# A change to a kernel

A Trainium2 kernel in raw Bass. Each change is traced through the code before it is run; then its result is given, and at the end why.

## The inputs

From the reference program:

~~~python
D_MODEL = 1024
BATCH = 1
SEQ = 256
DEPTH = 1
HEAD_DIM = 64
SCALE = HEAD_DIM ** -0.5
NSA_HEADS = 8
NSA_GROUPS = 2
NSA_HPG = NSA_HEADS // NSA_GROUPS
CMP_LEN = 32
CMP_STRIDE = 16
CMP_HIDDEN = 128
SEL_BLOCK = 64
SEL_TOPN = 8
WINDOW = 256
WIN_QBLOCK = 128
MOBA_HEADS = 4
MOBA_BLOCK = 256
MOBA_TOPK = 3
MEM_LEN = 256
MEM_HEADS = 4
GATHER_QCHUNK = 32
N_BRANCHES = 3
D_FF = -(-8 * D_MODEL // (3 * 256)) * 256
REL_BUCKETS = 32
REL_MAX_DIST = 128
N_BIAS_HEADS = NSA_HEADS + MOBA_HEADS
RMS_EPS = 1e-6
NEG_INF = -1e30
FORCE_SCORE = 1e4
NSA_Q_W = NSA_HEADS * HEAD_DIM
NSA_KV_W = NSA_GROUPS * HEAD_DIM
NSA_GATE_W = NSA_HEADS * 3
MOBA_W = MOBA_HEADS * HEAD_DIM
MEM_W = MEM_HEADS * HEAD_DIM
SPLIT_SIZES = (NSA_Q_W,) + (NSA_KV_W,) * 6 + (NSA_GATE_W,) + (MOBA_W,) * 3 + (MEM_W,) + (D_MODEL,) * N_BRANCHES
IN_WIDTH = sum(SPLIT_SIZES)
kernel_name = 'hybrid_nsa_moba_memory_block'
_drawn_inputs = setup_inputs
def setup_inputs(seed: int = 0) -> dict:
    key = jax.random.key(seed)
    ks = jax.random.split(key, 24)
    def nrm(k, shape, scale):
        return jax.random.normal(k, shape, jnp.float32) * scale
    def gain(k):
        return 1.0 + 0.05 * jax.random.normal(k, (DEPTH, D_MODEL), jnp.float32)
    return {
        'x': nrm(ks[0], (BATCH, SEQ, D_MODEL), 1.0),
        'mem': nrm(ks[1], (BATCH, MEM_LEN, D_MODEL), 1.0),
        'rel_bias': nrm(ks[2], (REL_BUCKETS, N_BIAS_HEADS), 0.1),
        'pre_mix_g': gain(ks[3]),
        'mem_norm_g': gain(ks[4]),
        'post_mix_g': gain(ks[5]),
        'w_in': nrm(ks[6], (DEPTH, D_MODEL, IN_WIDTH), D_MODEL ** -0.5),
        'cmp_pos_k': nrm(ks[7], (DEPTH, CMP_LEN, HEAD_DIM), 0.02),
        'cmp_w1_k': nrm(ks[8], (DEPTH, CMP_LEN * HEAD_DIM, CMP_HIDDEN), (CMP_LEN * HEAD_DIM) ** -0.5),
        'cmp_w2_k': nrm(ks[9], (DEPTH, CMP_HIDDEN, HEAD_DIM), CMP_HIDDEN ** -0.5),
        'cmp_pos_v': nrm(ks[10], (DEPTH, CMP_LEN, HEAD_DIM), 0.02),
        'cmp_w1_v': nrm(ks[11], (DEPTH, CMP_LEN * HEAD_DIM, CMP_HIDDEN), (CMP_LEN * HEAD_DIM) ** -0.5),
        'cmp_w2_v': nrm(ks[12], (DEPTH, CMP_HIDDEN, HEAD_DIM), CMP_HIDDEN ** -0.5),
        'w_mem_kv': nrm(ks[13], (DEPTH, D_MODEL, 2 * MEM_W), D_MODEL ** -0.5),
        'w_nsa_o': nrm(ks[14], (DEPTH, NSA_Q_W, D_MODEL), NSA_Q_W ** -0.5),
        'w_moba_o': nrm(ks[15], (DEPTH, MOBA_W, D_MODEL), MOBA_W ** -0.5),
        'w_mem_o': nrm(ks[16], (DEPTH, MEM_W, D_MODEL), MEM_W ** -0.5),
        'w_mix_out': nrm(ks[17], (DEPTH, D_MODEL, D_MODEL), D_MODEL ** -0.5),
        'pre_ffn_g': gain(ks[18]),
        'post_ffn_g': gain(ks[19]),
        'w_ffn_gate': nrm(ks[20], (DEPTH, D_MODEL, D_FF), D_MODEL ** -0.5),
        'w_ffn_up': nrm(ks[21], (DEPTH, D_MODEL, D_FF), D_MODEL ** -0.5),
        'w_ffn_down': nrm(ks[22], (DEPTH, D_FF, D_MODEL), D_FF ** -0.5),
    }
def setup_inputs(seed=0):
    import zlib
    import numpy as np
    out = dict(_drawn_inputs(seed))
    spreads = {}
    factors = {'mem_norm_g': 2.885, 'cmp_pos_k': 64.0, 'cmp_pos_v': 14.984, 'rel_bias': 3.505}
    for name, (base, spread) in spreads.items():
        noise = np.random.default_rng([zlib.crc32(name.encode()), seed]).standard_normal(out[name].shape)
        drawn = base * np.exp(spread * noise) if base else spread * noise
        out[name] = __import__('jax').numpy.asarray(drawn.astype(out[name].dtype))
    for name, factor in factors.items():
        out[name] = (out[name] * factor).astype(out[name].dtype)
    return out
~~~

## The kernel

This version passes the check below. Parts that the changes do not touch are left out, as marked.

~~~python
from contextlib import ExitStack
import concourse.bass as bass
from concourse import mybir
F32 = mybir.dt.float32
F32R = mybir.dt.float32r
ALU = mybir.AluOpType
ACT = mybir.ActivationFunctionType
AX = mybir.AxisListType.X
P = 128
SEQ = 256
TILES = SEQ // P
D = 1024
KD = D // P
HD = 64
SCALE = HD ** -0.5
NSA_H, GROUPS, HPG = 8, 2, 4
MOBA_H, MEM_H = 4, 4
BIAS_H = NSA_H + MOBA_H
CMP_LEN, CMP_STRIDE, CMP_HID = 32, 16, 128
NCMP = (SEQ - CMP_LEN) // CMP_STRIDE + 1
PAIRS = CMP_LEN // 2
# ... lines 22 to 26 left out
C_Q, C_KC, C_VC, C_KS, C_VS, C_KW, C_VW, C_GN = 0, 512, 640, 768, 896, 1024, 1152, 1280
C_QM, C_KM, C_VM, C_QX, C_GATES = 1304, 1560, 1816, 2072, 2328
ATT_W = C_GATES
SLICE = 512
ATT_TAIL = ATT_W - 4 * SLICE
RAW, SUBS = 4, 4
# ... lines 33 to 35 left out
U_GU, U_DOWN = 32, 54
UNITS = U_DOWN + 2 * KF // 4
V_GATE, V_MOBA, V_GATE_MEM, V_MEM, V_NSA, V_MIX, V_GU, V_DOWN = 24, 40, 42, 50, 52, 56, 2 * U_GU, 2 * U_DOWN
# ... lines 39 to 49 stand in the diff
        jobs.append(("moba", m, Q_MOBA + m, K_MOBA + m, NSA_H + m))
    for m in range(MEM_H):
        jobs.append(("mem", m, Q_MEM + m, K_MEM + m, None))
    for h in range(NSA_H):
        for kind, first in (("sel", K_SEL), ("win", K_WIN)):
# ... lines 55 to 65 left out
def build_layer(nc, a, out, g_scratch):
# ... lines 67 to 69 left out
    gxt, memt = a["gx"], a["memt"].rearrange("(k p) n -> p k n", p=P)
# ... lines 71 to 73 left out
    w_in, w_memkv = rows("w_in"), rows("w_mem_kv")
    w_nsa, w_moba, w_mem, w_mix = rows("w_nsa_o"), rows("w_moba_o"), rows("w_mem_o"), rows("w_mix_out")
    w_gate, w_up, w_down = rows("w_ffn_gate"), rows("w_ffn_up"), rows("w_ffn_down")
    with ExitStack() as ctx:
        def sb(name, shape, dt=F32, stack=ctx):
            return stack.enter_context(nc.sbuf_tensor(name, shape, dt))
        def psum(name, shape):
            return ctx.enter_context(nc.psum_tensor(name, shape, F32))
        def sem(name):
            return ctx.enter_context(nc.semaphore(name))
        raw = sb("raw", [P, RAW, 4, SLICE])
        wh = sb("wh", [P, SUBS, 2, SLICE], F32R)
        wl = sb("wl", [P, SUBS, 2, SLICE], F32R)
        xh = sb("xh", [P, KD, SEQ], F32R)
        with ExitStack() as early:
            gx = sb("gx", [P, G_ROOM + KD * SEQ], F32, early)
# ... lines 90 to 96 stand in the diff
        part = sb("part", [P, 2, 2, TILES])
        rstd = sb("rstd", [P, 8, TILES])
        small = sb("small", [P, 40])
        with ExitStack() as s:
            memh = sb("memh", [P, KD, SEQ], F32R, s)
            with ExitStack() as early:
                memt0 = sb("memt0", [P, KD, SEQ], F32, early)
            meml = sb("meml", [P, KD, SEQ], F32R, s)
            mems = sb("mems", [P, TILES, D], F32, s)
        gates = sb("gates", [P, TILES, 3 * D])
        with ExitStack() as s:
            w1 = sb("w1", [P, 2, PAIRS, CMP_HID], F32, s)
# ... lines 109 to 111 left out
        with ExitStack() as s:
# ... lines 113 to 122 left out
            with ExitStack() as early:
                rel = sb("rel", [BUCKETS, BIAS_H], F32, early)
# ... lines 125 to 138 stand in the diff
            w2v = sb("w2v", [CMP_HID, HD], F32, s)
            ckeys = sb("ckeys", [P, GROUPS, 2, 16], F32R, s)
# ... lines 141 to 154 left out
        acc = psum("acc", [P, 2, TILES, 512])
        sbank = psum("sbank", [P, 2, 512])
        ptb = psum("ptb", [P, 512])
        ob = psum("ob", [P, 512])
        quad = [sbank[:, 0], sbank[:, 1], ptb[:], ob[:]]
        loaded = [sem(f"loaded{i}") for i in range(RAW)]
        hi_done = sem("hi_done")
        lo_done = sem("lo_done")
        mm_done = sem("mm_done")
# ... lines 164 to 172 stand in the diff
        zeroed = sem("zeroed")
        dve_c = sem("dve_c")
        ssq_done, root_done, rstd_done = sem("ssq_done"), sem("root_done"), sem("rstd_done")
        tp_done, th_done, tl_done = sem("tp_done"), sem("th_done"), sem("tl_done")
        eps_set, bias_row = sem("eps_set"), sem("bias_row")
# ... lines 178 to 184 stand in the diff
        oh_done, ol_done = sem("oh_done"), sem("ol_done")
        silu_done, prod_done, at_done, ah_done, al_done = (sem("silu_done"), sem("prod_done"), sem("at_done"),
                                                           sem("ah_done"), sem("al_done"))
        y_done, m_done = sem("y_done"), sem("m_done")
        x1_done, fin_done = [sem("x1_done0"), sem("x1_done1")], [sem("fin_done0"), sem("fin_done1")]
        sq_done, sum_done, scaled = sem("sq_done"), sem("sum_done"), sem("scaled")
# ... lines 191 to 199 left out
        def stacked(beta, side):
            kind, first, step, second = QK_BATCHES[beta]
            h0 = first + second * side
            return slice(h0, h0 + step + 1, step)
        def qk_bank(beta):
            bank = ob[:] if beta == QK_LAST else sbank[:, beta % 2]
            return bank.rearrange("p (a n) -> p a n", a=2)
        def half_rows(side):
            return slice(HD * side, HD * side + HD)
        def pair_queries(dst, src):
            return (dst.rearrange("p (i g d) -> p g i d", g=GROUPS, i=HPG),
                    src.rearrange("p (g i d) -> p g i d", g=GROUPS, i=HPG))
        @block.sync
        def _(sp):
# ... lines 214 to 220 stand in the diff
                    sp.dma_start(dst, src).then_inc(loaded[slot], 32 // len(parts))
            def plain(u, src, k0, c0, w=SLICE):
                unit(u, u % RAW, [(raw[:, u % RAW, :, 0:w], src[:, k0:k0 + 4, c0:c0 + w])])
            def x_columns(k0, k1):
# ... lines 225 to 234 stand in the diff
            def projection(b):
# ... lines 236 to 289 left out
        def _(pool):
            nc.gpsimd.dma_start(rel[:], a["rel_bias"]).then_inc(biasd, 16)
            nc.gpsimd.dma_start(onehot[:], a["onehot"]).then_inc(biasd, 16)
            nc.gpsimd.dma_start(const0[:], a["const0"]).then_inc(constd, 16)
            nc.gpsimd.dma_start(post[:], a["post"]).then_inc(posd, 16)
            nc.gpsimd.memset(klo[:].bitcast(F32), 0.0).then_inc(zeroed, 1)
# ... lines 296 to 322 stand in the diff
            for t, seen in ((0, 7), (1, NCMP)):
                src = tb[:, 0:NSA_H, 96 + P * t:97 + P * t]
# ... lines 325 to 345 left out
            def residual(t):
# ... lines 347 to 351 left out
                nc.gpsimd.tensor_tensor(xs[:, t, SLICE:D], xs[:, t, SLICE:D], y, ALU.add).then_inc(x1_done[1], 1)
            pool.wait_ge(xsd, 16)
            for t in range(TILES):
                residual(t)
# ... lines 356 to 364 stand in the diff
                act.wait_ge(loaded[slot], first_load)
                if not (isinstance(v, int) and v < SUBS):
# ... lines 367 to 375 stand in the diff
                    u = v // 2
                    hi(v, u % RAW, v % 2, width(v), 32 * (u // RAW + 1))
                    split[0] += 1
# ... lines 379 to 383 left out
            def round_hi(r, j):
                act.wait_ge(tp_done, 4 * (r - 2) + j + 1)
                bank = quad[j]
                if r == 3:
                    t, k0 = j // 2, 4 * (j % 2)
# ... lines 389 to 394 left out
                for kk in range(2):
                    k = 2 * j + kk
# ... lines 397 to 418 stand in the diff
            act.wait_ge(xd, 16)
            act.wait_ge(eps_set, 1)
# ... lines 421 to 423 left out
            def evac_cols(b):
# ... lines 425 to 428 left out
                if b == B_MEMKV:
                    dst, i, w = kvm[:, 0, :], 0, SLICE
                else:
                    w, c = width(v_last), pat_col(SLICE * min(b, B_MEMKV))
                    dst, i = pat[:, 0, c:c + w], 1
                src = acc[:, b % 2, 0, 0:w]
                if b == B_ATT:
                    dst, src = pair_queries(dst, src)
                nc.scalar.activation(dst, src, ACT.Copy, scale=rstd[:, i, 0:1]).then_inc(ev[0], 1)
            def high_qk(beta):
                act.wait_ge(qk_pe, beta + 1)
                bank = qk_bank(beta)
                for side in range(2):
                    heads = stacked(beta, side)
                    if QK_BATCHES[beta][0] == "q":
                        ins = nc.scalar.activation(qst[half_rows(side), heads, :], bank[half_rows(side)], ACT.Copy)
                    else:
                        for dst_side in range(2):
# ... lines 447 to 457 stand in the diff
            for k in range(4):
# ... lines 459 to 474 left out
            act.wait_ge(ev[1], B_ATT + 3)
# ... lines 476 to 488 stand in the diff
                    act.wait_ge(ev[t], b)
# ... lines 490 to 503 left out
            for n in range(JOBS + 2):
# ... lines 505 to 508 left out
                if n < JOBS:
                    kind = jobs[n][0]
                    act.wait_ge(x_done, n + 1)
                    src = sbank if kind == "mem" else sx
# ... lines 513 to 607 left out
        @block.vector
# ... lines 609 to 621 stand in the diff
                    lo(v, v // 2 % RAW, v % 2, width(v))
                    split[0] += 1
            chain = [0]
            def link(ins):
                chain[0] += 1
                ins.then_inc(dve_c, 1)
                dve.wait_ge(dve_c, chain[0])
# ... lines 629 to 633 left out
            def round_lo(r, j):
                dve.wait_ge(th_done, 4 * (r - 2) + j + 1)
                bank = quad[j]
                if r == 3:
                    t, k0 = j // 2, 4 * (j % 2)
                    for kk in range(4):
                        k = k0 + kk
                        ins = nc.vector.scalar_tensor_tensor(xl[:, k, P * t:P * t + P], bank[:, P * kk:P * kk + P],
# ... lines 642 to 645 left out
                for kk in range(2):
                    k = 2 * j + kk
                    ins = nc.vector.scalar_tensor_tensor(xl[:, k, :], bank[:, 256 * kk:256 * kk + 256], 0.5,
                                                         xh[:, k, :].bitcast(F32), ALU.mult, ALU.subtract)
                ins.then_inc(tl_done, 1)
            def x_lo(k):
                dve.wait_ge(xh_done, k + 1)
                nc.vector.scalar_tensor_tensor(xl[:, k], xt0[:, k], gcol[:, KD + k:KD + k + 1], xh[:, k].bitcast(F32),
                                               ALU.mult, ALU.subtract).then_inc(xl_done, 1)
            def mem_lo(k):
                dve.wait_ge(memh_done, k + 1)
                nc.vector.scalar_tensor_tensor(meml[:, k], memt0[:, k], gcol[:, k:k + 1], memh[:, k].bitcast(F32),
                                               ALU.mult, ALU.subtract).then_inc(meml_done, 1)
# ... lines 659 to 672 stand in the diff
            nc.vector.memset(grow[:, 0:MASK_W], MASKED / SCALE)
            nc.vector.memset(grow[:, MASK_W + SEQ:G_W], 0.0).then_inc(grow_done, 1)
            def squares_of(i, src, t):
                nc.vector.tensor_tensor_reduce(out=src[:, t], in0=src[:, t], in1=src[:, t], scale=1.0, scalar=0.0, op0=ALU.mult,
                                               op1=ALU.add, accum_out=ssq[:, i, t:t + 1]).then_inc(ssq_done, 1)
# ... lines 678 to 684 left out
            def evac_cols(b):
# ... lines 686 to 688 left out
                if b == B_MEMKV:
                    dst, i, w = kvm[:, 1, :], 0, SLICE
                else:
                    w, c = width(v_last), pat_col(SLICE * min(b, B_MEMKV))
                    dst, i = pat[:, 1, c:c + w], 1
                src = acc[:, b % 2, 1, 0:w]
                if b == B_ATT:
                    dst, src = pair_queries(dst, src)
                nc.vector.tensor_scalar(dst, src, rstd[:, i, 1:2], None, ALU.mult).then_inc(ev[1], 1)
            def low_qk(beta):
# ... lines 699 to 706 stand in the diff
                    rows = half_rows(side)
                    heads = stacked(beta, side)
                    if QK_BATCHES[beta][0] == "q":
                        high, dst = qst[rows, heads, :], qst[half_rows(1 - side), heads, :]
                    else:
                        high, dst = khh[rows, heads, :], klo[rows, heads, :]
                    ins = nc.vector.tensor_tensor(dst, bank[rows], high.bitcast(F32), ALU.subtract)
                ins.then_inc(qk_ev[beta % 2], 1)
            evac_cols(0)
            evac_cols(1)
# ... lines 717 to 730 stand in the diff
            evac_cols(3)
            lo_to(19)
# ... lines 733 to 738 left out
            low_qk(5)
            dve.wait_ge(cmp_act, 1)
# ... lines 741 to 750 stand in the diff
            dve.wait_ge(cmp_act, 2)
            link(nc.vector.scalar_tensor_tensor(hx[:, 2, :], hx[:, 2, :], 1.0, hx[:, 0, :], ALU.add, ALU.mult))
            nc.vector.tensor_scalar(hidk[:], hx[:, 2, 0:2 * NCMP], 0.5, None, ALU.mult)
            dve.wait_ge(zeroed, 4)
            for i in range(HPG):
                ins = nc.vector.tensor_scalar(hidv[:, :, i, 0:NCMP],
                                              hx[:, 2, 2 * NCMP:4 * NCMP].rearrange("p (g c) -> p g c", g=GROUPS),
# ... lines 758 to 764 stand in the diff
                link(nc.vector.tensor_copy(ckeys[half_rows(g), g, 0, 0:NCMP], keys))
                nc.vector.tensor_tensor(ckeys[half_rows(g), g, 1, 0:NCMP], keys, ckeys[half_rows(g), g, 0, 0:NCMP].bitcast(F32),
                                        ALU.subtract)
            dve.wait_ge(zeroed, 5)
# ... lines 769 to 771 left out
            ins.then_inc(cmp_dve, 1)
            low_qk(6)
            evac_cols(5)
# ... lines 775 to 781 stand in the diff
                for g, bank in enumerate((ob, ptb)):
                    hs = slice(HPG * g, HPG * g + HPG)
                    products = bank[:, 0:2 * P].rearrange("p (t h a c) -> p a t h c", t=2, h=HPG, a=2)
                    ins = nc.vector.tensor_tensor(xc[:, :, hs, 0:NCMP], products[:, half, :, :, 0:NCMP],
# ... lines 786 to 807 left out
            for n in range(JOBS + 2):
# ... lines 809 to 842 left out
                if n == CMP_SLOT - 2:
# ... lines 844 to 848 left out
                    for t in range(TILES):
                        f8 = cst[:, 3, NSA_H * t:NSA_H * t + NSA_H]
                        ins = nc.vector.scalar_tensor_tensor(
# ... lines 852 to 946 left out
        def _(pe):
            def product(bank, h, l, k, t, slot, s, w, first, last):
                c = slice(P * t, P * t + P)
                nc.tensor.matmul(bank[:, 0:w], h[:, k, c], wh[:, slot, s, 0:w], start=first, stop=False)
# ... lines 951 to 957 stand in the diff
                                      first and s == 0, last and s == 1)
                    if t == 0 and last:
                        ins.then_inc(acc0_done, 1)
                ins.then_inc(mm_done, 1)
            def free_acc(b):
                if b < 2:
# ... lines 964 to 994 stand in the diff
                            ins = product(acc[:, b % 2, t], h, l, k0 + 2 * i + s, t, v % SUBS, s, SLICE,
                                          first and i == 0 and s == 0, i == subs - 1 and s == 1)
                        if t == 1:
                            ins.then_inc(mm_done, 1)
# ... lines 999 to 1002 left out
            def transpose_bank(r, j, src):
                bank = quad[j]
                if r == 3:
                    t, k0 = j // 2, 4 * (j % 2)
# ... lines 1007 to 1010 left out
                for kk in range(2):
                    for t in range(TILES):
                        ins = nc.tensor.transpose(bank[:, 256 * kk + P * t:256 * kk + P * t + P],
                                                  src[:, t, P * (2 * j + kk):P * (2 * j + kk) + P], ident)
                ins.then_inc(tp_done, 1)
# ... lines 1016 to 1023 stand in the diff
                for t in range(TILES):
                    pe.wait_ge(ev[t], blocks_ready)
                if beta >= 2:
# ... lines 1027 to 1034 stand in the diff
                ins.then_inc(qk_pe, 1)
# ... lines 1036 to 1053 stand in the diff
                                           start=True, stop=True)
                ins.then_inc(cmp_pe, 1)
            def logits(dst, q, t, high, low):
                cols = slice(P * t, P * t + P)
# ... lines 1058 to 1082 stand in the diff
            def scores(n):
                kind, _h, q, k, _bh = jobs[n]
                if n == 0:
                    pe.wait_ge(qk_ev[1], 3)
                    pe.wait_ge(qk_ev[0], 4)
# ... lines 1088 to 1093 left out
            def turn(n):
                kind = jobs[n][0]
                pe.wait_ge(p_done, n + 1)
# ... lines 1097 to 1103 stand in the diff
                ins.then_inc(t_done, 1)
            def values(n):
# ... lines 1106 to 1112 left out
                dst = ob[HD * (h % 2):HD * (h % 2) + HD]
# ... lines 1114 to 1128 left out
                nc.tensor.matmul(dst[:, c0:256], v[1], pts[:, n % 2, 256:512 - c0], start=False, stop=ends).then_inc(pv_done, 1)
            for n in range(JOBS + 2):
# ... lines 1131 to 1137 stand in the diff
                            ins = nc.tensor.transpose(ptb[:, 256 * g + P * t:256 * g + P * t + P],
                                                      pcz[:, t, g].rearrange("p i c -> p (i c)"), ident)
# ... lines 1140 to 1224 left out
NAMES = ["x", "mem", "rel_bias", "pre_mix_g", "mem_norm_g", "post_mix_g", "w_in", "cmp_pos_k", "cmp_w1_k", "cmp_w2_k",
         "cmp_pos_v", "cmp_w1_v", "cmp_w2_v", "w_mem_kv", "w_nsa_o", "w_moba_o", "w_mem_o", "w_mix_out",
         "pre_ffn_g", "post_ffn_g", "w_ffn_gate", "w_ffn_up", "w_ffn_down"]
def kernel(**inputs):
# ... lines 1229 to 1232 left out
    arrays = {f"in_{n}": np.ascontiguousarray(inputs[n]) for n in NAMES}
# ... lines 1234 to 1246 stand in the diff
    build_layer(nc, a, out, g_scratch)
    r = run_bass_kernel_spmd(nc, [arrays], core_ids=[0])
    return r.results[0]["out_0"]
~~~

## The check

Each version is built for the chip and then run in the instruction-level simulator with its race detector on. The run must end, and the outputs must be finite and agree with the reference within bounds. A version can fail by a data race, a semaphore race, a deadlock, NaN or inf, wrong values, a read of memory that it has not written, or a refusal by the build. The simulator fills memory that was never written with NaN and refuses most reads of bytes that still belong to an earlier tile.

## Change 1, to the kernel above

~~~diff
--- before.py
+++ after.py
@@ -39,11 +39,13 @@
 JOBS = 24
 Q_NSA, Q_MOBA, Q_MEM, Q_HEADS = 0, 8, 12, 16
 K_MEM, K_SEL, K_WIN, K_MOBA, K_HEADS = 0, 4, 6, 8, 12
-QK_BATCHES = [("q", Q_NSA, 1, 4), ("q", Q_NSA + 2, 1, 4), ("compress", 0, 0, 0), ("k", K_SEL, 2, 1),
+QK_BATCHES = [("compress", 0, 0, 0), ("q", Q_NSA, 1, 4), ("q", Q_NSA + 2, 1, 4), ("k", K_SEL, 2, 1),
               ("q", Q_MOBA, 2, 1), ("k", K_MOBA, 2, 1), ("k", K_MEM, 2, 1), ("q", Q_MEM, 2, 1)]
-QK_COMPRESS, QK_LAST = 2, 7
+QK_COMPRESS, QK_LAST = 0, 7
 G_W, MASK_W = 384, 127
-G_ROOM = 32
+G_ROOM = 64
+PIECES = 8
+CMP_W, CMP_ZERO, CMP_POS = 32, 30, 31
 def job_plan():
     jobs = []
     for m in range(MOBA_H):
@@ -90,7 +92,8 @@
         sb("gains", [P, G_ROOM])
         xl = sb("xl", [P, KD, SEQ], F32R)
         gcol, xt0 = gx[:, 0:3 * KD], gx[:, G_ROOM:].rearrange("p (k n) -> p k n", k=KD)
-        const0 = sb("const0", [P, P + TILES])
+        const0 = sb("const0", [P, P + TILES + GROUPS * NCMP])
+        add_groups = const0[:, P + TILES:]
         ident, row_any = const0[:, 0:P], const0[:, P:P + TILES]
         eps = sb("eps", [P, 1])
         ssq = sb("ssq", [P, 8, TILES])
@@ -125,14 +128,15 @@
                 onehot = sb("onehot", [BUCKETS, SEQ], F32, early)
                 grow = sb("grow", [BIAS_H, G_W], F32, early)
             with ExitStack() as early:
-                kvc = sb("kvc", [P, 2, SEQ], F32, early)
+                sums = sb("sums", [P, 2, CMP_HID], F32, early)
                 hx = sb("hx", [P, 3, 4 * NCMP], F32, early)
                 hidk = sb("hidk", [P, GROUPS * NCMP], F32, early)
+                sb("above_grow", [P, 192], F32, early)
                 hidv = sb("hidv", [P, GROUPS, HPG, 32], F32, early)
-                gcmp = sb("gcmp", [P, 2, PAIRS, GROUPS * NCMP], F32, early)
+                gcmp = sb("gcmp", [P, 2, PAIRS, CMP_W], F32, early)
             sx = sb("sx", [P, 2, 512], F32, s)
             pts = sb("pts", [P, 2, 512], F32, s)
-            post = sb("post", [P, 2, CMP_LEN], F32, s)
+            post = sb("post", [P, 2, PAIRS], F32, s)
             c_km = C_KM - SLICE
             pcz = pat[:, :, c_km:c_km + GROUPS * HPG * 32].rearrange("p t (g i c) -> p t g i c", g=GROUPS, i=HPG)
             w2k = sb("w2k", [CMP_HID, 2, HD], F32, s)
@@ -164,9 +168,9 @@
         acc0_done = sem("acc0_done")
         ev = [sem("ev0"), sem("ev1")]
         xd, xsd, memd, memtd = sem("xd"), sem("xsd"), sem("memd"), sem("memtd")
-        xtd = [sem(f"xtd{i}") for i in range(4)]
+        xtd = [sem(f"xtd{i}") for i in range(5)]
         constd = sem("constd")
-        sub0d = [sem(f"sub0d{i}") for i in range(2)]
+        sub0d, sub2d = [sem(f"sub0d{i}") for i in range(2)], sem("sub2d")
         posd, biasd, cmpd, gpostd = sem("posd"), sem("biasd"), sem("cmpd"), sem("gpostd")
         grow_done, g_stored, tb_d = sem("grow_done"), sem("g_stored"), sem("tb_d")
         out_d = sem("out_d")
@@ -178,7 +182,7 @@
         xh_done, xl_done, memh_done, meml_done = sem("xh_done"), sem("xl_done"), sem("memh_done"), sem("meml_done")
         tbc_done = sem("tbc_done")
         qk_pe, qk_hi, qk_ev = sem("qk_pe"), sem("qk_hi"), [sem("qk_ev0"), sem("qk_ev1")]
-        cmp_g, cmp_pe, cmp_dve, cmp_act = sem("cmp_g"), sem("cmp_pe"), sem("cmp_dve"), sem("cmp_act")
+        cmp_pos, cmp_g, cmp_pe, cmp_dve, cmp_act = sem("cmp_pos"), sem("cmp_g"), sem("cmp_pe"), sem("cmp_dve"), sem("cmp_act")
         s_done, x_done, e_done, r_done, p_done = (sem("s_done"), sem("x_done"), sem("e_done"), sem("r_done"),
                                                   sem("p_done"))
         t_done, te_done, pv_done = sem("t_done"), sem("te_done"), sem("pv_done")
@@ -214,7 +218,8 @@
             def free_slot(u):
                 if isinstance(u, int) and u < RAW:
                     return
-                sp.wait_ge(lo_done, 2 * (u - RAW) + 3)
+                d = u - RAW
+                sp.wait_ge(lo_done, 4 * d + 4 if isinstance(d, int) and d < 2 else 2 * d + 6)
             def unit(u, slot, parts):
                 free_slot(u)
                 for dst, src in parts:
@@ -225,10 +230,15 @@
                 return slice(G_ROOM + SEQ * k0, G_ROOM + SEQ * k1)
             for s in range(2):
                 sp.dma_start(raw[:, 0, s], w_in[:, s, 0:SLICE]).then_inc(sub0d[s], 16)
-            sp.dma_start(gx[:, x_columns(2, 4)], gxt[:, x_columns(2, 4)]).then_inc(xtd[2], 16)
             sp.dma_start(raw[:, 0, 2:4], w_in[:, 2:4, 0:SLICE]).then_inc(loaded[0], 32)
-            sp.dma_start(gx[:, x_columns(4, 8)], gxt[:, x_columns(4, 8)]).then_inc(xtd[3], 16)
-            plain(1, w_in, 4, 0)
+            for half in range(2):
+                k = 4 + 2 * half
+                sp.dma_start(gx[:, x_columns(k, k + 2)], gxt[:, x_columns(k, k + 2)]).then_inc(xtd[3 + half], 16)
+                load = sp.dma_start(raw[:, 1, 2 * half:2 * half + 2], w_in[:, k:k + 2, 0:SLICE])
+                if half == 0:
+                    load.then_inc(sub2d, 16)
+                else:
+                    load.then_inc(loaded[1], 32)
             plain(2, w_in, 0, SLICE)
             plain(3, w_in, 4, SLICE)
             sp.dma_start(x0[:], xf).then_inc(xd, 16)
@@ -296,27 +306,16 @@
             nc.gpsimd.memset(ckeys[:].bitcast(F32), 0.0).then_inc(zeroed, 1)
             nc.gpsimd.memset(tbc[:, 0], MASKED / SCALE).then_inc(zeroed, 1)
             nc.gpsimd.memset(hidv[:], 0.0).then_inc(zeroed, 1)
+            nc.gpsimd.memset(gcmp[:, :, :, CMP_ZERO:CMP_ZERO + 1], 0.0).then_inc(cmp_pos, 1)
+            pool.wait_ge(posd, 16)
+            nc.gpsimd.tensor_copy(gcmp[:, :, :, CMP_POS:CMP_POS + 1], post[:].rearrange("p k (j o) -> p k j o", o=1)).then_inc(cmp_pos, 1)
             pool.wait_ge(mm_done, 4)
             for kv, name in enumerate(("cmp_w1_k", "cmp_w1_v")):
                 nc.gpsimd.dma_start(w1[:, kv], a[name][0].rearrange("(j p) n -> p j n", p=P)).then_inc(cmpd, 16)
             for rep in range(2):
                 nc.gpsimd.dma_start(w2k[:, rep, :], a["cmp_w2_k"][0]).then_inc(cmpd, 16)
             nc.gpsimd.dma_start(w2v[:], a["cmp_w2_v"][0]).then_inc(cmpd, 16)
-            pool.wait_ge(posd, 16)
-            pool.wait_ge(qk_ev[0], 2)
-            pool.wait_ge(zeroed, 4)
-            pieces = 0
-            for kv in range(2):
-                for g in range(GROUPS):
-                    for jj in range(2):
-                        src = kvc[HD * g:HD * g + HD, kv, jj:jj + 1]
-                        pos = post[HD * g:HD * g + HD, kv, jj:jj + 1]
-                        nc.gpsimd.tensor_tensor(
-                            gcmp[HD * jj:HD * jj + HD, kv, :, NCMP * g:NCMP * g + NCMP],
-                            bass.AP(src.tensor, src.offset, [src.ap[0], [2, PAIRS], [CMP_STRIDE, NCMP]]),
-                            bass.AP(pos.tensor, pos.offset, [pos.ap[0], [2, PAIRS], [0, NCMP]]), ALU.add).then_inc(cmp_g, 1)
-                        pieces += 1
-                        pool.wait_ge(cmp_g, pieces)
+            pool.wait_ge(qk_pe, QK_COMPRESS + 1)
             nc.gpsimd.memset(vcz, 0.0).then_inc(zeroed, 1)
             pool.wait_ge(tb_d, 16)
             pool.wait_ge(zeroed, 3)
@@ -356,9 +355,9 @@
             nc.gpsimd.dma_start(gpost[:], bass.AP(a["post_ffn_g"].tensor, 0, [[0, P], [1, D]])).then_inc(gpostd, 16)
         @block.scalar
         def _(act):
-            for s in range(2):
-                cols = slice((0, G_ROOM + SEQ)[s], G_ROOM + SEQ * (s + 1))
-                nc.scalar.dma_start(gx[:, cols], gxt[:, cols]).then_inc(xtd[s], 16)
+            for i, (k0, k1) in enumerate(((0, 1), (1, 2), (2, 4))):
+                cols = slice(G_ROOM + SEQ * k0 if k0 else 0, G_ROOM + SEQ * k1)
+                nc.scalar.dma_start(gx[:, cols], gxt[:, cols]).then_inc(xtd[i], 16)
             nc.scalar.preload_act_table(ACT.Sqrt)
             split = [0]
             def hi(v, slot, half, w, first_load):
@@ -367,9 +366,14 @@
                     act.wait_ge(mm_done, v - SUBS + 1)
                 k = (2 * slot + half) % SUBS
                 nc.scalar.activation(wh[:, k, :, 0:w], raw[:, slot, 2 * half:2 * half + 2, 0:w], ACT.Copy).then_inc(hi_done, 1)
-            def first_hi(s):
-                act.wait_ge(sub0d[s], 16)
-                nc.scalar.activation(wh[:, 0, s], raw[:, 0, s], ACT.Copy).then_inc(hi_done, 1)
+            def first_hi(k):
+                if k < 2:
+                    act.wait_ge(sub0d[k], 16)
+                elif k in (4, 5):
+                    act.wait_ge(sub2d, 16)
+                else:
+                    act.wait_ge(loaded[k // 4], 32)
+                nc.scalar.activation(wh[:, k // 2, k % 2], raw[:, k // 4, k % 4], ACT.Copy).then_inc(hi_done, 1)
             def hi_to(v_end):
                 while split[0] <= min(v_end, 2 * UNITS - 1):
                     v = split[0]
@@ -397,22 +401,17 @@
                     ins = nc.scalar.activation(xh[:, k, :], bank[:, 256 * kk:256 * kk + 256], ACT.Copy, scale=0.5)
                 ins.then_inc(th_done, 1)
             def x_hi(k):
-                if k in (0, 1, 2, 4):
-                    act.wait_ge(xtd[min(k, 3)], 16)
+                act.wait_ge(xtd[k if k < 2 else 1 + k // 2], 16)
                 nc.scalar.activation(xh[:, k], xt0[:, k], ACT.Copy, scale=gcol[:, KD + k:KD + k + 1]).then_inc(xh_done, 1)
             def mem_hi(k):
                 nc.scalar.activation(memh[:, k], memt0[:, k], ACT.Copy, scale=gcol[:, k:k + 1]).then_inc(memh_done, 1)
             def roots(i, t0=0, t1=TILES):
                 nc.scalar.activation(small[:, 2 * i + t0:2 * i + t1], ssq[:, i, t0:t1], ACT.Sqrt, bias=eps[:],
                                      scale=1.0 / D).then_inc(root_done, 1)
-            for s in range(2):
-                x_hi(s)
-                first_hi(s)
-            split[0] = 1
-            for v in range(1, 4):
-                x_hi(2 * v)
-                x_hi(2 * v + 1)
-                hi_to(v)
+            for k in range(PIECES):
+                x_hi(k)
+                first_hi(k)
+            split[0] = SUBS
             def squares_of(i, src, t):
                 nc.scalar.activation(src[:, t], src[:, t], ACT.Square, accum_out=ssq[:, i, t:t + 1]).then_inc(ssq_done, 1)
             hi_to(6)
@@ -447,11 +446,23 @@
                             ins = nc.scalar.activation(khh[half_rows(dst_side), heads, :], bank[half_rows(side)], ACT.Copy)
                 ins.then_inc(qk_hi, 1)
             evac_cols(0)
+            def compress_input(kv):
+                bank = qk_bank(QK_COMPRESS)
+                for g in range(GROUPS):
+                    for jj in range(2):
+                        src = bank[HD * g:HD * g + HD, kv, jj:jj + 1]
+                        ins = nc.scalar.activation(gcmp[HD * jj:HD * jj + HD, kv, :, NCMP * g:NCMP * g + NCMP],
+                                                   bass.AP(src.tensor, src.offset, [src.ap[0], [2, PAIRS], [CMP_STRIDE, NCMP]]),
+                                                   ACT.Copy)
+                ins.then_inc(cmp_g, 1)
             evac_cols(1)
             hi_to(11)
-            high_qk(0)
+            act.wait_ge(qk_pe, QK_COMPRESS + 1)
+            compress_input(0)
             hi_to(12)
             high_qk(1)
+            hi_to(13)
+            high_qk(2)
             evac_cols(2)
             hi_to(15)
             act.wait_ge(memtd, 16)
@@ -476,13 +487,12 @@
             nc.scalar.activation(gsig[:], pat[:, :, pat_col(C_GN):pat_col(C_GN) + 3 * NSA_H], ACT.Tanh,
                     scale=0.5).then_inc(cmp_act, 1)
             evac_cols(4)
-            hi_to(23)
-            act.wait_ge(cmp_dve, 1)
+            act.wait_ge(cmp_dve, 2)
             nc.scalar.activation(hx[:, 2, :], hx[:, 1, :], ACT.Tanh, scale=0.7978845608028654).then_inc(cmp_act, 1)
             hi_to(24)
             high_qk(6)
             evac_cols(5)
-            act.wait_ge(cmp_dve, 4)
+            act.wait_ge(cmp_dve, 5)
             nc.scalar.activation(xc[:, :, :, 0:NCMP], xc[:, :, :, 0:NCMP], ACT.Exp, scale=SCALE).then_inc(cmp_act, 1)
             def evac_gate(b, v_last):
                 for t in range(TILES):
@@ -609,13 +619,14 @@
         def _(dve):
             split = [0]
             def lo(v, slot, half, w):
-                dve.wait_ge(hi_done, v + 2)
+                dve.wait_ge(hi_done, v + 1 + SUBS)
                 k = (2 * slot + half) % SUBS
                 nc.vector.tensor_tensor(wl[:, k, :, 0:w], raw[:, slot, 2 * half:2 * half + 2, 0:w],
                                         wh[:, k, :, 0:w].bitcast(F32), ALU.subtract).then_inc(lo_done, 1)
-            def first_lo(s):
-                dve.wait_ge(hi_done, s + 1)
-                nc.vector.tensor_tensor(wl[:, 0, s], raw[:, 0, s], wh[:, 0, s].bitcast(F32), ALU.subtract).then_inc(lo_done, 1)
+            def first_lo(k):
+                dve.wait_ge(hi_done, k + 1)
+                nc.vector.tensor_tensor(wl[:, k // 2, k % 2], raw[:, k // 4, k % 4], wh[:, k // 2, k % 2].bitcast(F32),
+                                        ALU.subtract).then_inc(lo_done, 1)
             def lo_to(v_end):
                 while split[0] <= min(v_end, 2 * UNITS - 1):
                     v = split[0]
@@ -659,14 +670,10 @@
             nc.vector.memset(eps[:], EPS).then_inc(eps_set, 1)
             def reciprocals(i, slot):
                 nc.vector.reciprocal(rstd[:, slot, :], small[:, 2 * i:2 * i + 2]).then_inc(rstd_done, 1)
-            for s in range(2):
-                x_lo(s)
-                first_lo(s)
-            split[0] = 1
-            for v in range(1, 4):
-                x_lo(2 * v)
-                x_lo(2 * v + 1)
-                lo_to(v)
+            for k in range(PIECES):
+                x_lo(k)
+                first_lo(k)
+            split[0] = SUBS
             dve.wait_ge(bias_row, 1)
             nc.vector.tensor_scalar(grow[:, MASK_W:MASK_W + SEQ], ob[0:BIAS_H, 0:SEQ], 1.0 / SCALE, None,
                                     ALU.mult).then_inc(grow_done, 1)
@@ -699,8 +706,13 @@
                 bank = qk_bank(beta)
                 if beta == QK_COMPRESS:
                     dve.wait_ge(qk_pe, beta + 1)
-                    dve.wait_ge(g_stored, 16)
-                    nc.vector.tensor_copy(kvc[:], bank).then_inc(qk_ev[0], 1)
+                    for g in range(GROUPS):
+                        for jj in range(2):
+                            src = bank[HD * g:HD * g + HD, 1, jj:jj + 1]
+                            ins = nc.vector.tensor_copy(gcmp[HD * jj:HD * jj + HD, 1, :, NCMP * g:NCMP * g + NCMP],
+                                                        bass.AP(src.tensor, src.offset,
+                                                                [src.ap[0], [2, PAIRS], [CMP_STRIDE, NCMP]]))
+                    ins.then_inc(qk_ev[0], 1)
                     return
                 dve.wait_ge(qk_hi, beta + 1 if beta < QK_COMPRESS else beta)
                 for side in range(2):
@@ -717,14 +729,15 @@
             lo_to(11)
             low_qk(0)
             lo_to(12)
+            dve.wait_ge(zeroed, 1)
             low_qk(1)
+            lo_to(13)
+            low_qk(2)
             evac_cols(2)
-            low_qk(2)
             lo_to(15)
             for k in range(4):
                 mem_lo(k)
             lo_to(16)
-            dve.wait_ge(zeroed, 1)
             low_qk(3)
             for k in range(4, KD):
                 mem_lo(k)
@@ -741,10 +754,13 @@
             link(nc.vector.tensor_scalar(gsig[:], gsig[:], 0.5, 0.5, ALU.mult, ALU.add))
             gview = gsig[:].rearrange("p t (h b) -> p t h b", b=3)
             dve.wait_ge(rstd_done, 2)
+            lo_to(21)
+            dve.wait_ge(cmp_pe, 1)
+            dve.wait_ge(g_stored, 16)
+            nc.vector.tensor_copy(sums[:].rearrange("p k n -> p (k n)"), ob[:, 0:2 * CMP_HID]).then_inc(cmp_dve, 1)
             evac_cols(4)
-            lo_to(23)
-            dve.wait_ge(cmp_pe, 1)
-            link(nc.vector.tensor_copy(hx[:, 0, :], ob[:, 0:4 * NCMP]))
+            dve.wait_ge(cmp_pe, 2)
+            link(nc.vector.tensor_copy(hx[:, 0, :], ob[:, 256:256 + 4 * NCMP]))
             link(nc.vector.tensor_tensor(hx[:, 1, :], hx[:, 0, :], hx[:, 0, :], ALU.mult))
             link(nc.vector.tensor_scalar(hx[:, 1, :], hx[:, 1, :], 0.044715, 1.0, ALU.mult, ALU.add))
             nc.vector.tensor_tensor(hx[:, 1, :], hx[:, 1, :], hx[:, 0, :], ALU.mult).then_inc(cmp_dve, 1)
@@ -758,7 +774,7 @@
                                               0.5, None, ALU.mult)
             ins.then_inc(cmp_dve, 1)
             lo_to(24)
-            dve.wait_ge(cmp_pe, 2)
+            dve.wait_ge(cmp_pe, 3)
             for g in range(GROUPS):
                 keys = ob[half_rows(g), 64 + NCMP * g:64 + NCMP * g + NCMP]
                 nc.vector.tensor_copy(ckeys[half_rows(1 - g), g, 0, 0:NCMP], keys)
@@ -775,7 +791,7 @@
             dve.wait_ge(tbc_done, 2)
             dve.wait_ge(tb_d, 16)
             x16 = xc[:].rearrange("p t h c -> p (t h) c")[:, :, 0:NCMP]
-            dve.wait_ge(cmp_pe, 4)
+            dve.wait_ge(cmp_pe, 5)
             dve.wait_ge(tbc_done, 2)
             dve.wait_ge(tb_d, 16)
             for half, other in ((1, tbc), (0, xc)):
@@ -951,7 +967,7 @@
                 nc.tensor.matmul(bank[:, 0:w], h[:, k, c], wl[:, slot, s, 0:w], start=False, stop=False)
                 return nc.tensor.matmul(bank[:, 0:w], l[:, k, c], wh[:, slot, s, 0:w], start=False, stop=last)
             def sub(v, slot, parity, h, l, k0, w, first, last):
-                pe.wait_ge(lo_done, v + 2)
+                pe.wait_ge(lo_done, v + 1 + SUBS)
                 for t in range(TILES):
                     for s in range(2):
                         ins = product(acc[:, parity, t], h, l, k0 + s, t, slot, s, w,
@@ -964,31 +980,38 @@
                     return
                 for t in range(TILES):
                     pe.wait_ge(ev[t], b - 1)
-            def whole_block(b, v0, subs, h, l, k0=0, w=SLICE, ready=None, after=None, first=0):
+            def whole_block(b, v0, subs, h, l, k0=0, w=SLICE, ready=None, after=None):
                 free_acc(b)
-                for i in range(first, subs):
+                for i in range(subs):
                     if ready is not None:
                         ready(i)
                     sub(v0 + i, (v0 + i) % SUBS, b % 2, h, l, k0 + 2 * i, w, i == 0, i == subs - 1)
                     for work in (after or {}).get(i, ()):
                         work()
-            def first_sub():
-                for s in range(2):
-                    pe.wait_ge(hi_done, s + 1)
+            def first_block(after):
+                for k in range(PIECES):
+                    slot, s = k // 2, k % 2
+                    pe.wait_ge(hi_done, k + 1)
                     for t in range(TILES):
-                        nc.tensor.matmul(acc[:, 0, t], xh[:, s, P * t:P * t + P], wh[:, 0, s], start=(s == 0), stop=False)
-                    pe.wait_ge(xl_done, s + 1)
-                    pe.wait_ge(lo_done, s + 1)
+                        nc.tensor.matmul(acc[:, 0, t], xh[:, k, P * t:P * t + P], wh[:, slot, s], start=(k == 0), stop=False)
+                    pe.wait_ge(xl_done, k + 1)
+                    pe.wait_ge(lo_done, k + 1)
                     for t in range(TILES):
-                        nc.tensor.matmul(acc[:, 0, t], xh[:, s, P * t:P * t + P], wl[:, 0, s], start=False, stop=False)
-                        ins = nc.tensor.matmul(acc[:, 0, t], xl[:, s, P * t:P * t + P], wh[:, 0, s], start=False, stop=False)
-                ins.then_inc(mm_done, 1)
+                        nc.tensor.matmul(acc[:, 0, t], xh[:, k, P * t:P * t + P], wl[:, slot, s], start=False, stop=False)
+                        ins = nc.tensor.matmul(acc[:, 0, t], xl[:, k, P * t:P * t + P], wh[:, slot, s], start=False,
+                                               stop=(k == PIECES - 1))
+                        if t == 0 and k == PIECES - 1:
+                            ins.then_inc(acc0_done, 1)
+                    if s == 1:
+                        ins.then_inc(mm_done, 1)
+                    if k in after:
+                        after[k]()
             def by_tiles(b, v0, subs, h, l, k0, ready=None, after=None, first=True):
                 for t in range(TILES):
                     for i in range(subs):
                         v = v0 + i
                         if t == 0:
-                            pe.wait_ge(lo_done, v + 2)
+                            pe.wait_ge(lo_done, v + 1 + SUBS)
                         if ready is not None and i % 2 == 0:
                             pe.wait_ge(tl_done, ready + 2 * t + i // 2 + 1)
                         for s in range(2):
@@ -1016,8 +1039,6 @@
             def relative_bias():
                 pe.wait_ge(biasd, 2 * 16)
                 nc.tensor.matmul(ob[0:BIAS_H, 0:SEQ], rel[:], onehot[:], start=True, stop=True).then_inc(bias_row, 1)
-            def x_ready(i):
-                pe.wait_ge(xl_done, 2 * i + 2)
             def mem_ready(i):
                 pe.wait_ge(meml_done, 2 * i + 2)
             def qk_batch(beta, blocks_ready, sources):
@@ -1027,8 +1048,10 @@
                     pe.wait_ge(qk_ev[beta % 2], beta // 2)
                 if beta == 0:
                     pe.wait_ge(constd, 16)
+                if beta == 2:
+                    pe.wait_ge(cmp_g, 1)
                 if beta == QK_LAST:
-                    pe.wait_ge(cmp_dve, 4)
+                    pe.wait_ge(cmp_dve, 5)
                 for i, src in enumerate(sources):
                     for t in range(TILES):
                         ins = nc.tensor.transpose(qk_bank(beta)[:, i, P * t:P * t + P], src(t), ident)
@@ -1036,18 +1059,25 @@
             def col(c):
                 c = pat_col(c)
                 return lambda t: pat[:, t, c:c + P]
-            def compress_1(part):
-                if part == 0:
-                    pe.wait_ge(cmp_g, 8)
-                    pe.wait_ge(cmpd, 5 * 16)
-                steps = [(kv, j) for kv in range(2) for j in range(PAIRS)]
-                for kv, j in steps[11 * part:11 * part + 11]:
-                    ins = nc.tensor.matmul(ob[:, 2 * NCMP * kv:2 * NCMP * (kv + 1)], w1[:, kv, j, :], gcmp[:, kv, j, :],
-                                           start=(j == 0), stop=(j == PAIRS - 1))
-                if part == 2:
-                    ins.then_inc(cmp_pe, 1)
+            def compress_1():
+                pe.wait_ge(cmp_pos, 2)
+                pe.wait_ge(cmp_g, 1)
+                pe.wait_ge(qk_ev[0], 1)
+                pe.wait_ge(cmpd, 5 * 16)
+                for kv in range(2):
+                    for j in range(PAIRS):
+                        c = 32 * (j % 4)
+                        ins = nc.tensor.matmul(ob[c:c + 32, CMP_HID * kv:CMP_HID * (kv + 1)], gcmp[:, kv, j, :], w1[:, kv, j, :],
+                                               start=(j < 4), stop=(j >= PAIRS - 4))
+                ins.then_inc(cmp_pe, 1)
+            def add_column_groups():
+                pe.wait_ge(cmp_dve, 1)
+                for kv in range(2):
+                    ins = nc.tensor.matmul(ob[:, 256 + 2 * NCMP * kv:256 + 2 * NCMP * (kv + 1)], sums[:, kv], add_groups,
+                                           start=True, stop=True)
+                ins.then_inc(cmp_pe, 1)
             def compress_2():
-                pe.wait_ge(cmp_dve, 2)
+                pe.wait_ge(cmp_dve, 3)
                 nc.tensor.matmul(ob[:, 64:64 + 2 * NCMP], w2k[:].rearrange("p r d -> p (r d)"), hidk[:], start=True, stop=True)
                 for g in range(GROUPS):
                     ins = nc.tensor.matmul(ob[:, 128 + HD * g:128 + HD * g + HD], hidv[:, g].rearrange("p i c -> p (i c)"), w2v[:],
@@ -1058,25 +1088,28 @@
                 nc.tensor.matmul(dst, qst[:, q, cols], high, start=True, stop=False)
                 return nc.tensor.matmul(dst, qst[:, q, cols], low, start=False, stop=True)
             def compressed_scores(g):
-                pe.wait_ge(cmp_dve, 3)
+                pe.wait_ge(cmp_dve, 4)
                 for h in range(HPG * g, HPG * g + HPG):
                     for t in range(TILES):
                         c = 32 * (HPG * t + h % HPG)
                         ins = nc.tensor.matmul((ob, ptb)[g][:, c:c + 32], qst[:, Q_NSA + h, P * t:P * t + P],
                                                ckeys[:, g].rearrange("p a c -> p (a c)"), start=True, stop=True)
                 ins.then_inc(cmp_pe, 1)
-            first_sub()
-            whole_block(0, 0, 4, xh, xl, ready=x_ready, after={1: [relative_bias]}, first=1)
+            still = bass.AP(eps, 0, [[1, P], [0, 512]])
+            pe.wait_ge(eps_set, 1)
+            for w in (512, 512, 256):
+                nc.tensor.matmul(ptb[:, 0:w], still[:, 0:P], still[:, 0:w], start=True, stop=True)
+            first_block(after={5: relative_bias})
             whole_block(1, 4, 4, xh, xl)
-            whole_block(2, 8, 4, xh, xl, after={0: [lambda: qk_batch(0, 1, [col(C_Q), col(C_Q + P)])],
-                                                1: [lambda: qk_batch(1, 1, [col(C_Q + 2 * P), col(C_Q + 3 * P)])],
-                                                3: [lambda: qk_batch(2, 2, [col(C_KC), col(C_VC)])]})
+            whole_block(2, 8, 4, xh, xl, after={0: [lambda: qk_batch(0, 2, [col(C_KC), col(C_VC)])],
+                                                1: [lambda: qk_batch(1, 1, [col(C_Q), col(C_Q + P)])],
+                                                2: [lambda: qk_batch(2, 1, [col(C_Q + 2 * P), col(C_Q + 3 * P)])]})
             whole_block(3, 12, 4, xh, xl, after={1: [lambda: qk_batch(3, 3, [col(C_KS), col(C_KW)])]})
             whole_block(B_MEMKV, 16, 4, memh, meml, ready=mem_ready,
                         after={0: [lambda: qk_batch(4, 4, [col(C_QM), col(C_QM + P)])],
-                               1: [lambda: qk_batch(5, 4, [col(C_KM), col(C_KM + P)]), lambda: compress_1(0)],
-                               2: [lambda: compress_1(1)],
-                               3: [lambda: compress_1(2)]})
+                               1: [lambda: qk_batch(5, 4, [col(C_KM), col(C_KM + P)])],
+                               2: [compress_1],
+                               3: [add_column_groups]})
             whole_block(B_TAIL, 20, 4, xh, xl, w=ATT_TAIL,
                         after={1: [lambda: qk_batch(6, 5, [lambda t: kvm[:, t, 0:P], lambda t: kvm[:, t, P:2 * P]]), compress_2],
                                3: [lambda: compressed_scores(0), lambda: compressed_scores(1)]})
@@ -1097,7 +1130,7 @@
                 if n:
                     pe.wait_ge(te_done, t_count(n) - 1)
                 else:
-                    pe.wait_ge(cmp_dve, 4)
+                    pe.wait_ge(cmp_dve, 5)
                 pieces = [(0, 0), (P, P), (2 * P, 2 * P)] if kind != "mem" else [(0, 0), (2 * P, P), (P, 2 * P), (3 * P, 3 * P)]
                 for src, dst in pieces:
                     ins = nc.tensor.transpose(ptb[:, dst:dst + P], sx[:, n % 2, src:src + P], ident)
@@ -1131,7 +1164,7 @@
                 if n < JOBS:
                     scores(n)
                 if n == CMP_SLOT:
-                    pe.wait_ge(cmp_dve, 5)
+                    pe.wait_ge(cmp_dve, 6)
                     pe.wait_ge(te_done, CMP_SLOT - 1)
                     for g in range(GROUPS):
                         for t in range(TILES):
@@ -1234,13 +1267,15 @@
     rows = np.arange(SEQ).reshape(TILES, P).T
     eye = np.eye(P, dtype=np.float32)
     sees_block = (rows >= CMP_LEN - 1).astype(np.float32)
-    arrays["in_const0"] = np.concatenate([eye, sees_block], axis=1)
+    group_rows = np.eye(CMP_W, GROUPS * NCMP, dtype=np.float32)
+    group_rows[CMP_POS] = 1.0
+    arrays["in_const0"] = np.concatenate([eye, sees_block, np.tile(group_rows, (P // CMP_W, 1))], axis=1)
     arrays["in_onehot"] = bucket_onehot()
     gains = np.concatenate([np.asarray(inputs[n])[0].reshape(KD, P).T for n in ("mem_norm_g", "pre_mix_g", "pre_ffn_g")], axis=1)
     xt = np.asarray(inputs["x"])[0].T.reshape(KD, P, SEQ).transpose(1, 0, 2).reshape(P, KD * SEQ)
     arrays["in_gx"] = np.concatenate([gains, np.zeros((P, G_ROOM - 3 * KD), np.float32), xt], axis=1)
     arrays["in_memt"] = np.ascontiguousarray(np.asarray(inputs["mem"])[0].T)
-    arrays["in_post"] = np.stack([np.tile(np.asarray(inputs[n])[0].T, (2, 1)) for n in ("cmp_pos_k", "cmp_pos_v")], axis=1)
+    arrays["in_post"] = np.stack([np.asarray(inputs[n])[0].reshape(PAIRS, 2 * HD).T for n in ("cmp_pos_k", "cmp_pos_v")], axis=1)
     a = {n[3:]: nc.dram_tensor(n, v.shape, F32, kind="ExternalInput").ap() for n, v in arrays.items()}
     out = nc.dram_tensor("out_0", (1, SEQ, D), F32, kind="ExternalOutput").ap()
     g_scratch = nc.dram_tensor("g_scratch", (BIAS_H, G_W), F32, kind="Internal").ap()
~~~

### Trace

1. Hunks in order.
- `QK_BATCHES`: compress becomes beta 0; `G_ROOM` 64; `PIECES`, `CMP_W/ZERO/POS`.
- `const0` gains 30 columns, `add_groups`.
- `kvc` becomes `sums`; pad `above_grow`; `gcmp` width 32; `post` [P,2,16].
- New semaphores `xtd[4]`, `sub2d`, `cmp_pos`.
- SP: `free_slot` thresholds; split loads of x and unit 1.
- Pool: writes `gcmp` columns 30, 31; gather loop removed; `vcz` memset now waits `qk_pe>=1`.
- ACT: three `gx` loads, `first_hi(k)`, `x_hi`, `compress_input(0)`, `high_qk(2)`, `cmp_dve` waits +1, `hi_to(23)` removed.
- DVE: `hi_done` offset, `first_lo`, `low_qk(0)` gathers kv=1, `zeroed` wait earlier, `sums` copy, `cmp_pe` waits +1.
- PE: `lo_done` offset, `first_block`, `cmp_g` wait, new `compress_1`, `add_column_groups`, warm-up matmuls into `ptb`, batch order, `cmp_dve` waits +1.
- Host: `group_rows`, `post` layout.

2. Counters `hi_done`/`lo_done`. Eight pieces give 1..8; sub v≥4 gives 8+(v−3)=v+5=`v + 1 + SUBS`, matching DVE and PE waits. `free_slot`: u=4 waits 4 (pieces 0-3, raw slot 0); u=5 waits 8; u=6, d=2, waits 10 = sub 5, the second half of unit 2; u=7 waits 12 = sub 7. `mm_done` rises at k=1,3,5,7, so `hi(4)` waiting 1 frees wh slot 0 after pieces 0,1. Counts agree.

3. Loads. `x_hi(k)` waits xtd index 0,1,2,2,3,3,4,4: k=2,3 come from ACT's third DMA, k=4,5 from `xtd[3]`, k=6,7 from `xtd[4]`. `first_hi`: k=2,3 wait `loaded[0]` 32, k=4,5 `sub2d`, k=6,7 `loaded[1]` 32. Reuse of slot 1 (u=5) waits `loaded[1]` 64 = 32+32. Each of the `x_hi` and `first_hi` waits has one DMA behind it. In `first_block` the first matmul reads `xh[:,k]` after `hi_done>=k+1`, raised by the ACT instruction following `x_hi(k)`, and ACT is strict FIFO.

4. Does `gcmp` alias live bytes? The second `early` stack overlays `rel`, `onehot`, `grow`. With 32 buckets: `rel` 48 B, `onehot` 1024 B, `grow` 1536 B end near 2608 B. `sums` 1024 + `hx` 720 + `hidk` 120 + `above_grow` 768 = 2632 B, so `hidv` and `gcmp` start above `grow`, given like alignment padding. `sums` overlays `rel`/`onehot`; its copy waits `g_stored`, downstream of `bias_row`. Early Pool writes to `gcmp` are clear of those tiles. Further overlaps with lines 113-122 are left out.

5. `cmp_dve`: new `sums` copy is 1, gelu argument 2, `hidv` 3, `ckeys` 4; every waiter is shifted by one. `cmp_pe`: `compress_1` 1, `add_column_groups` 2, `compress_2` 3, scores 4 and 5; DVE waits 1, 2, 3, 5. Consistent.

6. Can the new order deadlock? PE `qk_batch(0, 2, …)` after sub 8 needs `ev` 2, given by `evac_cols(1)` on ACT and DVE before `hi_to(11)`; `hi(11)` needs `mm_done` 8. `qk_batch(2)` after sub 10 needs `qk_ev[0]>=1` and `cmp_g`, both reached with only `hi(11)` ahead. `hi_to(13)` needs `mm_done` 10 (sub 9). `add_column_groups` needs `cmp_dve` 1: DVE first does `lo_to(21)`, needing `hi(21)`, `mm_done` 18 (sub 17), earlier than `compress_1` after sub 18. ACT's `hi` calls to 21 sit in left-out lines; the old order reached `lo_to(23)` there similarly. No cycle shows in the printed lines.

7. PSUM values in `compress_1`. j=0..3 start in quadrants 0..3 at c=0,32,64,96; the Trainium skill, PSUM — Partial Sum Buffer, states that groups in different quadrants of a bank are independent. kv=1's `start` clears bits only after kv=0 has finished; its data stay. `add_column_groups` sums rows 32q+n across quadrants and adds row 31 (pos·w1) to every column; row 30 is zero times zero weight. `post` partition p=64jj+d holds pos[2j+jj,d], matching `gcmp` rows. Largest gather index 1+30+16·14=255, in range. Output widths 60 at `ob[256:316]`, read by `hx`. The arithmetic reproduces the old layer.

8. Who reads the compress bank? `qk_bank(0)` = `sbank[:, 0]`, one 512-column bank viewed as [P,2,256]; kv selects a column half of that same bank. ACT: `act.wait_ge(qk_pe, QK_COMPRESS + 1)` then `compress_input(0)` reads `bank[HD*g:HD*g+64, 0, …]`. DVE: `dve.wait_ge(qk_pe, beta + 1)` then reads `bank[HD*g:HD*g+64, 1, …]`. Both cover partitions 0-127, all four quadrants. Is either ordered after the other? DVE's preceding `lo_to(11)` waits `hi_done` 16, raised by `hi(11)`, which precedes `compress_input`. The compress branch returns before the `qk_hi` wait; `cmp_g` is waited only by PE. ACT waits on nothing from DVE's `qk_ev[0]`. Both engines are released by the same increment `qk_pe`=1. The Trainium skill, PSUM — Partial Sum Buffer, states that two engines on one bank × quadrant collide, ScalarE read against VectorE read included, even on disjoint columns. In the old code only DVE read this bank, and for other batches `low_qk` waits `qk_hi`. This is an unordered pair on one bank on every schedule.

9. Removed Pool block: its waits were `posd>=16`, `qk_ev[0]>=2`, `zeroed>=4`, `cmp_g`. The `vcz` memset now follows `qk_pe>=1`, when the KC/VC columns have been transposed; the definition of `vcz` is left out. If it overlays query columns of `pat`, batches 1 and 2 still read them; the printed lines do not settle it.

10. Warm-up matmuls. `still` is `eps` with free step 0, written before `eps_set`; fp32 output of 512 columns fills `ptb`, unread until later overwritten with `start=True`. On a zero step for a TensorE operand the Trainium skill does not say. `compress_1` outputs at partition 96 are a listed column tile position.

11. Use of `ob`. DVE reads `ob[:, 0:256]` after `cmp_pe` 1, and PE's next `ob` write waits `cmp_dve` 1. The `hx` copy waits `cmp_pe` 2, and `compress_2` waits `cmp_dve` 3. `qk_batch(3)` into `sbank[:,1]` waits `qk_ev[1]>=1` from `low_qk(1)`, behind `qk_hi` 1. These are ordered by printed waits.

12. Weighing. Counters, layouts and values close. The open fault is step 8: ACT `compress_input(0)` and DVE `low_qk(0)` read `sbank[:, 0]` in the same quadrants with no semaphore between them. A build refusal of the zero-step operand would come earlier but has no support in the printed material. The forecast is a PSUM bank conflict reported as a data race, with a pass remaining possible if reads against reads go unflagged.

Verdict before the run: it fails with a data race (chance of passing: 35 in 100).

### Result

The version failed with a data race.

~~~text
PsumBankConflict: PSUM bank conflict (core 0): Activation READ(sbank) and the earlier DVE READ(sbank) both use PSUM bank 4, partitions 0-31, and nothing orders them: the earlier instruction is DVE instruction #36 and engine Activation is only synchronized with DVE instructions through #33.
Prior Instruction I-1212 : DVE TensorCopy out=[dt.float32@gcmp_set+66048:[[1024, 64], [32, 16], [1, 15]]] in=[dt.float32@sbank_set+257:[[1024, 64], [2, 16], [16, 15]]] 
Current Instruction I-439 : ACT Activation wait:S[qk_pe]>=1 out=[dt.float32@gcmp_set:[[1024, 64], [32, 16], [1, 15]]] in=[dt.float32@sbank_set:[[1024, 64], [2, 16], [16, 15]], 0, 1, 0] func=ActivationFunctionType.Copy 
~~~

## Trying a fix

Step 8 found this: DVE #36 reads `sbank_set+257` (kv 1, jj 1) while the Activation at `sbank_set` (kv 0), released by `qk_pe>=1`, is synchronized only through #33. Both use bank 4, partitions 0-31. DVE must wait for `cmp_g`, raised by the last ACT gather.

~~~diff
--- before.py
+++ after.py
@@ -707,4 +707,5 @@
                 if beta == QK_COMPRESS:
                     dve.wait_ge(qk_pe, beta + 1)
+                    dve.wait_ge(cmp_g, 1)
                     for g in range(GROUPS):
                         for jj in range(2):
~~~

`cmp_g` rises once, after all four ACT reads, so every DVE read of the bank follows them. ACT reaches `compress_input(0)` needing only `hi(11)` and `qk_pe`, and DVE has finished `lo_to(11)` by then, so no cycle appears. No count changes, and PE already waits for both readers before batch 2. The left-out definition of `vcz`, the overlays under `gcmp` and the zero-step warm-up operand could still hide a second fault. Chance of passing: 85 in 100.

The patched version passed the check.

The run confirms that the `cmp_g` wait orders the two reads, and passes; the patched version was not run on a chip. It cures the fault and gives up the overlap of the two gathers. DVE need not have finished `lo_to(11)` when ACT reaches `compress_input(0)`, as the try says. No cycle follows all the same, because in the printed lines nothing that ACT or PE needs before `cmp_g` rises comes after the new wait on DVE.

## Why change 1 failed

The rule that decides the case comes from the Trainium skill, PSUM — Partial Sum Buffer: two engines on one bank and quadrant collide, read against read and disjoint columns included. Before the change VectorE alone read the compress batch; in the other batches `qk_hi` put its reads after ScalarE's. On a chip (not run) the same page gives status 1004 and mostly wrong read data when the two reads overlap.

The trace in hindsight. Step 8 decided it and holds. The result settles step 12's doubt: reads against reads are flagged. It also settles step 10's doubt for the build, which accepted the zero-step `still` operand. Step 4 rested on like padding and on the left-out lines 113 to 122, step 6 on left-out `hi` calls, and step 9 on the left-out `vcz`; the patch touches none of those lines, and the patched version shows no fault in the simulator.

To carry over. When the evacuation of a PSUM result is split between ScalarE and VectorE, map each read to its bank and 32-partition quadrant; if they coincide, even on disjoint columns, look for a wait between the two readers, since a shared wait on the producer does not order them.
